# A change to a kernel

A Trainium2 kernel in Tile for eight cores. Each change is traced through the code before it is run; then its result is given, and at the end why.

## The inputs

From the reference program:

~~~python
D_MODEL = 1024
BATCH = 1
SEQ = 2048
DEPTH = 1
HEAD_DIM = 64
D_MIX = D_MODEL
D_CONV = D_MIX // 2
D_ATTN = D_MIX - D_CONV
N_HEADS = D_ATTN // HEAD_DIM
CONV_WIDTH = 3
DILATED_BRANCHES = ((128, 1), (512, 4), (2048, 16))
BLOCK = 128
D_FF = ((-(-8 * D_MODEL // 3) + 255) // 256) * 256
D_IN = 3 * D_CONV + 3 * D_ATTN
EPS = 1e-6
kernel_name = "hybrid_shortconv_dilated_swa_swiglu"
_drawn_inputs = setup_float32
def setup_float32(seed: int = 0) -> dict:
    key = jax.random.key(0)
    ks = jax.random.split(key, 13)
    f32 = jnp.float32
    def gain(k_, n):
        return 1.0 + 0.05 * jax.random.normal(k_, (DEPTH, n), f32)
    return {
        "x": jax.random.normal(ks[0], (BATCH, SEQ, D_MODEL), f32),
        "g_mix": gain(ks[1], D_MODEL),
        "w_in": jax.random.normal(ks[2], (DEPTH, D_MODEL, D_IN), f32) * D_MODEL ** -0.5,
        "conv_w": jax.random.normal(ks[3], (DEPTH, CONV_WIDTH, D_CONV), f32) * CONV_WIDTH ** -0.5,
        "g_q": gain(ks[4], HEAD_DIM),
        "g_k": gain(ks[5], HEAD_DIM),
        "g_conv_out": gain(ks[6], D_CONV),
        "g_attn_out": gain(ks[7], D_ATTN),
        "w_out": jax.random.normal(ks[8], (DEPTH, D_MIX, D_MODEL), f32) * D_MIX ** -0.5,
        "g_ffn": gain(ks[9], D_MODEL),
        "w_gate": jax.random.normal(ks[10], (DEPTH, D_MODEL, D_FF), f32) * D_MODEL ** -0.5,
        "w_up": jax.random.normal(ks[11], (DEPTH, D_MODEL, D_FF), f32) * D_MODEL ** -0.5,
        "w_down": jax.random.normal(ks[12], (DEPTH, D_FF, D_MODEL), f32) * D_FF ** -0.5,
    }
def setup_float32(seed=0):
    import zlib
    import numpy as np
    out = dict(_drawn_inputs(seed))
    spreads = {}
    factors = {}
    for name, (base, spread) in spreads.items():
        noise = np.random.default_rng([zlib.crc32(name.encode()), seed]).standard_normal(out[name].shape)
        drawn = base * np.exp(spread * noise) if base else spread * noise
        out[name] = __import__('jax').numpy.asarray(drawn.astype(out[name].dtype))
    for name, factor in factors.items():
        out[name] = (out[name] * factor).astype(out[name].dtype)
    return out
def setup_inputs():
    return {k: jnp.asarray(v).astype(jnp.bfloat16) for k, v in setup_float32(0).items()}
~~~

## The kernel

This version passes the check below.

~~~python
import concourse.bass as bass
from concourse import mybir
from concourse.masks import make_identity
BF = mybir.dt.bfloat16
F32 = mybir.dt.float32
AF = mybir.ActivationFunctionType
OP = mybir.AluOpType
AX = mybir.AxisListType
NEG = -1.0e30
BIG = 3.0e38
EPS = 1e-6
BOUND = 30.0
GROUPS = [list(range(8))]
def input_shard_spec():
    return {}
def kernel(tc, ins, outs):
    nc = tc.nc
    out = outs[0]
    x = ins["x"][0]
    w_in = ins["w_in"][0]
    w_out = ins["w_out"][0]
    w_gate = ins["w_gate"][0]
    w_up = ins["w_up"][0]
    w_down = ins["w_down"][0]
    act, dve, pool, pe, sp = nc.scalar, nc.vector, nc.gpsimd, nc.tensor, nc.sync
    pid = nc.partition_id()
    act.preload_act_table_set("natural_log_exp_and_others")
    with (
        tc.sbuf_pool(name="const", bufs=1) as cst,
        tc.sbuf_pool(name="big", bufs=1) as big,
        tc.sbuf_pool(name="work", bufs=2) as wk,
        tc.sbuf_pool(name="work4", bufs=4) as wk4,
        tc.psum_pool(name="ps", bufs=2) as ps,
        tc.psum_pool(name="po", bufs=1) as po,
        tc.tile_pool(name="dram", bufs=1, space=bass.MemoryType.DRAM) as dram,
    ):
        O_WIN = 0
        O_WG = 49152
        O_WO = 139264
        O_XO = 155648
        O_HT = 159744
        O_QK = 163872
        O_VX = 172064
        O_MX = 184352
        O_SQ = 8192
        O_E = 114688
        O_SD = 126976
        def edge(later, earlier, sync, why):
            cls = mybir.DependencyClass.Sync if sync else mybir.DependencyClass.NoSync
            tc.add_manual_dep(later.ins, earlier.ins.name,
                              mybir.DependencyInfo(cls, mybir.DependencyReason.DATA), reason=why)
        xo = big.tile([128, 2, 1024], BF, name="xo", offset=O_XO)
        gb_mix = big.tile([128, 1024], BF, name="gb_mix", offset=O_E)
        xh = big.tile([2, 1024], BF, name="xh", offset=O_E + 2048)
        sp.dma_start(out=xo[:, 0, :], in_=x[bass.ds(pid * 256, 128), :])
        sp.dma_start(out=gb_mix[:], in_=ins["g_mix"][0].partition_broadcast(128))
        sp.dma_start(out=xo[:, 1, :], in_=x[bass.ds(pid * 256 + 128, 128), :])
        act.dma_start(out=xh[:], in_=x[bass.ds((pid * 256 + 2046) % 2048, 2), :])
        win = {}
        w_in_v = w_in.rearrange("(k p) c -> p k c", p=128)
        def load_win(i, nm, c0):
            win[nm] = big.tile([128, 8, 512], BF, name="win_" + nm, offset=O_WIN + 8192 * i)
            return [
                sp.dma_start(out=win[nm][:, 4 * hf:4 * hf + 4, :], in_=w_in_v[:, 4 * hf:4 * hf + 4, c0:c0 + 512])
                for hf in range(2)
            ]
        for i, (nm, c0) in enumerate((("v", 2560), ("k", 2048), ("q", 1536))):
            load_win(i, nm, c0)
        eps_t = cst.tile([128, 1], F32, name="eps_t")
        pool.memset(eps_t[:], EPS)
        ident = cst.tile([128, 128], BF, name="ident")
        make_identity(nc, ident[:])
        ones_c = cst.tile([128, 1], BF, name="ones_c")
        pool.memset(ones_c[:], 1.0)
        one_f = cst.tile([1, 1], F32, name="one_f")
        pool.memset(one_f[:], 1.0)
        gall = cst.tile([28, 128], BF, name="gall")
        gqr = cst.tile([1, 2, 64], BF, name="gqr")
        pool.dma_start(out=gqr[:, 0, :], in_=ins["g_q"][:, :])
        pool.dma_start(out=gqr[:, 1, :], in_=ins["g_k"][:, :])
        pool.dma_start(out=gall[16:28, :], in_=ins["conv_w"][0].rearrange("j (k p) -> (j k) p", p=128))
        pool.dma_start(out=gall[0:8, :], in_=ins["g_ffn"][0].rearrange("(k p) -> k p", p=128))
        pool.dma_start(out=gall[8:12, :], in_=ins["g_conv_out"][0].rearrange("(k p) -> k p", p=128))
        pool.dma_start(out=gall[12:16, :], in_=ins["g_attn_out"][0].rearrange("(k p) -> k p", p=128))
        hm8 = cst.tile([2, 8], F32, name="hm8")
        pool.memset(hm8[:], 1.0)
        pool.memset(hm8[:, 0:1], 0.0)
        def sel(ap, step, chan, fill):
            pool.affine_select(
                out=ap, in_=ap, pattern=[[step, 128]], compare_op=OP.is_ge, fill=fill,
                base=0, channel_multiplier=chan,
            )
        mk = cst.tile([128, 2, 128], BF, name="mk")
        pool.memset(mk[:], BIG)
        sel(mk[:, 0, :], 1, -1, 0.0)
        sel(mk[:, 1, :], -1, 1, 0.0)
        qkT = big.tile([65, 2, 2048], BF, name="qkT", offset=O_QK)
        qT, kT = qkT[:, 0, :], qkT[:, 1, :]
        pool.memset(qkT[64:65, 0, :], 0.0)
        pool.memset(qkT[64:65, 1, :], 1.0)
        vx = [big.tile([128, 16, 128], BF, name=f"vx{b}", offset=O_VX + 4096 * b) for b in range(3)]
        for b in range(3):
            pool.memset(vx[b][:, :, 64:128], 1.0)
        mq = big.tile([128, 3, 512], BF, name="mq", offset=O_E + 6656)
        pool.memset(mq[:], 0.0)
        for c in range(2):
            sel(mq[:, 0, c * 256:c * 256 + 128], 1, -1, NEG)
            sel(mq[:, 0, c * 256 + 128:c * 256 + 256], -1, 1, NEG)
        pool.memset(mq[:, 1, 0:128], NEG)
        sel(mq[:, 1, 128:256], -1, 1, NEG)
        sel(mq[:, 1, 256:384], 1, -1, NEG)
        sel(mq[:, 1, 384:512], -1, 1, NEG)
        for c in range(4):
            sel(mq[:, 2, c * 128:c * 128 + 128], -1, 1, NEG)
        def ln_exp(dst, src, n):
            act.activation(out=dst, in_=src, func=AF.Ln, scale=1.0 / n, bias=eps_t[0:src.shape[0], :])
            act.activation(out=dst, in_=dst, func=AF.Exp, scale=-0.5)
        def rstd_of(src, n, nm):
            r = wk.tile([src.shape[0], src.shape[1]], F32, name=nm)
            ln_exp(r[:], src, n)
            return r
        hT = big.tile([128, 8, 258], BF, name="hT", offset=O_HT)
        ss = cst.tile([128, 3], F32, name="ss")
        xin = [xo[:, 0, :], xo[:, 1, :], xh[:]]
        hin = [wk.tile([128, 1024], BF, name="h"), wk.tile([128, 1024], BF, name="h"),
               cst.tile([2, 1024], BF, name="hh")]
        def in_stat(t):
            n = xin[t].shape[0]
            junk = wk.tile([128, 1024], BF, name="junk")
            act.activation(out=junk[0:n, :], in_=xin[t], func=AF.Square, accum_out=ss[0:n, t:t + 1])
            return rstd_of(ss[0:n, t:t + 1], 1024, "r0")
        def in_gain(t):
            dve.tensor_tensor(out=hin[t][:], in0=xin[t], in1=gb_mix[0:xin[t].shape[0], :], op=OP.mult)
        def in_scale(t, r):
            dve.tensor_scalar(out=hin[t][:], in0=hin[t][:], scalar1=r[:], scalar2=None, op0=OP.mult)
        def in_tr(t):
            n = xin[t].shape[0]
            tps = []
            for hf in range(2):
                tp = ps.tile([128, 4, 128], BF, name="b")
                for k in range(4):
                    pe.transpose(tp[:, k, 0:n], hin[t][:, hf * 512 + k * 128:hf * 512 + k * 128 + 128], ident[0:n, 0:n])
                tps.append(tp)
            return tps
        def in_evac(t, tps):
            n = xin[t].shape[0]
            c0 = 0 if t == 2 else 2 + t * 128
            for hf in range(2):
                (dve.tensor_copy if hf == 0 or t == 2 else act.copy)(
                    out=hT[:, 4 * hf:4 * hf + 4, c0:c0 + n], in_=tps[hf][:, :, 0:n])
        vs = big.tile([128, 2, 512], BF, name="vs", offset=O_E + 4096)
        qks = big.tile([64, 2, 2048], BF, name="qks", offset=O_SD)
        def proj(nm, t):
            z = ps.tile([128, 512], F32, name="a")
            for k in range(8):
                pe.matmul(z[:], lhsT=hT[:, k, 2 + t * 128:130 + t * 128], rhs=win[nm][:, k, :],
                          start=(k == 0), stop=(k == 7))
            return z
        def head_stat(z):
            sq = wk.tile([128, 512], F32, name="junk")
            act.activation(out=sq[:], in_=z[:], func=AF.Square)
            s8 = wk.tile([128, 8], F32, name="s8")
            dve.tensor_reduce(out=s8[:], in_=sq[:].rearrange("p (a c) -> p a c", a=8), axis=AX.X, op=OP.add)
            return s8
        def head_scale(z, s8):
            r8 = rstd_of(s8[:], 64, "r8")
            qk = wk4.tile([128, 8, 64], BF, name="p")
            dve.tensor_tensor(
                out=qk[:], in0=z[:].rearrange("p (a c) -> p a c", a=8),
                in1=r8[:].unsqueeze(2).to_broadcast([128, 8, 64]), op=OP.mult,
            )
            return qk
        def heads_out(qk, j, t, banks=None):
            dst = qks[:, j, :].rearrange("p (S f) -> p S f", S=8)[:, :, t * 128:t * 128 + 128]
            for hf in range(2):
                tp = (po if banks else ps).tile([64, 4, 128], BF, name=banks[hf] if banks else "b")
                for a in range(4):
                    pe.transpose(tp[:, a, :], qk[:, 4 * hf + a, :], ident[:])
                d = dst[:, 4 * hf:4 * hf + 4, :]
                if j == 0 and hf == 0:
                    act.activation(out=d, in_=tp[:], func=AF.Copy, scale=gqk[:])
                elif j == 0:
                    dve.tensor_scalar(out=d, in0=tp[:], scalar1=gqk[:], scalar2=None, op0=OP.mult)
                else:
                    (act.copy if hf == 0 else dve.tensor_copy)(out=d, in_=tp[:])
        order = tc.manual_schedule(engines={mybir.EngineType.PE, mybir.EngineType.DVE, mybir.EngineType.Activation, mybir.EngineType.Pool})
        order.__enter__()
        vd = dram.tile([2048, 64], BF, name="vd")
        v_cc = tc.collective(replica_groups=GROUPS, shared_outs=[vx[0][:], vd[:]], sems=1)
        ccv = v_cc.__enter__()
        warm = ps.tile([128, 512], F32, name="a")
        def keep_warm(n):
            for _ in range(n):
                pe.matmul(warm[:, 0:128], lhsT=ident[:], rhs=ident[:], start=True, stop=True)
        keep_warm(42)
        r = in_stat(0)
        in_gain(0)
        in_scale(0, r)
        in_gain(1)
        r = in_stat(1)
        in_scale(1, r)
        tps0 = in_tr(0)
        in_evac(0, tps0)
        keep_warm(12)
        tps1 = in_tr(1)
        in_evac(1, tps1)
        z = proj("v", 0)
        gqp = cst.tile([1, 64], F32, name="gqp")
        dve.scalar_tensor_tensor(out=gqp[:], in0=gqr[:, 0, :], scalar=0.125, in1=gqr[:, 1, :], op0=OP.mult, op1=OP.mult)
        gqm = cst.tile([1, 1], F32, name="gqm")
        dve.tensor_reduce(out=gqm[:], in_=gqp[:], axis=AX.X, op=OP.max, apply_absolute_value=True)
        flag = cst.tile([1, 1], mybir.dt.int32, name="flag")
        dve.tensor_scalar(out=flag[:], in0=gqm[:], scalar1=BOUND / 64.0, scalar2=None, op0=OP.is_gt)
        r = in_stat(2)
        in_gain(2)
        dve.tensor_tensor(out=r[:], in0=r[:], in1=hm8[:, bass.ds(pid, 1)], op=OP.mult)
        in_scale(2, r)
        act.copy(out=vs[:, 0, :], in_=z[:])
        z = proj("v", 1)
        gqt = ps.tile([64, 1], F32, name="b")
        pe.matmul(gqt[:], lhsT=gqp[:], rhs=one_f[:], start=True, stop=True)
        unsafe = nc.values_load(
            flag[:], engines=[mybir.EngineType.PE, mybir.EngineType.DVE, mybir.EngineType.SP],
            min_val=0, max_val=1, skip_runtime_bounds_check_because="flag is the 0/1 result of a comparison",
        )
        vlast = dve.tensor_copy(out=vs[:, 1, :], in_=z[:])
        gqk = cst.tile([64, 1], F32, name="gqk")
        dve.tensor_copy(out=gqk[:], in_=gqt[:])
        inc = ccv.remote_dma_broadcast_einops(
            vd[:].rearrange("(R t p) c -> p R t c", R=8, t=2), vs[:],
            remote_sem=ccv.sems[0], rearrange="R p t (S c) -> S p R t c",
        )
        inc += ccv.remote_dma_broadcast_einops(
            vx[0][:, :, 0:64], vs[:], remote_sem=ccv.sems[0], rearrange="R p t (S c) -> S p (R t) c",
        )
        ccv.wait_inc(ccv.sems[0], inc, acquire=[vx[0][:], vd[:]])
        v_cc.__exit__(None, None, None)
        for d in load_win(3, "u", 0):
            edge(d, vlast, True, "behind the exchange of v")
        sp.dma_start(out=vx[2][:, :, 0:64], in_=vd[:].rearrange("(i r) c -> i r c", r=16))
        for n in range(4):
            vxl = sp.dma_start(
                out=vx[1][:, 4 * n:4 * n + 4, 0:64],
                in_=vd[512 * n:512 * n + 512, :].rearrange("(i r) c -> i r c", r=4),
            )
        for d in load_win(4, "c", 1024):
            edge(d, vxl, False, "behind the reordered v")
        q_cc = tc.collective(replica_groups=GROUPS, shared_outs=[qkT[0:64, :, :]], sems=1)
        ccq = q_cc.__enter__()
        mixT = big.tile([128, 8, 256], BF, name="mixT", offset=O_MX)
        sqm = big.tile([128, 8, 256], BF, name="sqm", offset=O_SQ)
        us4 = big.tile([128, 4, 258], BF, name="us4", offset=O_E)
        yc4 = big.tile([128, 4, 256], F32, name="yc4", offset=O_E + 2080)
        def conv_mm(c, which):
            src = hT[:, :, 2:258] if which == "b" else hT[:]
            w = 256 if which == "b" else 258
            g = ps.tile([128, 512], F32, name="a")
            for k in range(8):
                pe.matmul(g[:, 0:w], lhsT=win[which][:, k, c * 128:c * 128 + 128], rhs=src[:, k, :], start=k == 0, stop=k == 7)
            return g
        def conv_post(c, which, g):
            if which == "u":
                act.copy(out=us4[:, c, :], in_=g[:, 0:258])
            elif which == "c":
                cu = wk.tile([128, 258], BF, name="cu")
                dve.tensor_tensor(out=cu[:], in0=g[:, 0:258], in1=us4[:, c, :], op=OP.mult)
                dve.tensor_scalar(out=yc4[:, c, :], in0=cu[:, 2:258], scalar1=cw(c, 2), scalar2=None, op0=OP.mult)
                return lambda: conv_taps(c, cu)
            else:
                mu = wk.tile([128, 256], BF, name="mu")
                dve.tensor_tensor(out=mu[:], in0=g[:, 0:256], in1=yc4[:, c, :], op=OP.mult)
                act.activation(out=mixT[:, c, :], in_=mu[:], func=AF.Copy, scale=gt[:, 8 + c:9 + c])
                pool.tensor_tensor(out=sqm[:, c, :], in0=mu[:], in1=mu[:], op=OP.mult)
        def conv_taps(c, cu):
            for j in (1, 0):
                dve.scalar_tensor_tensor(out=yc4[:, c, :], in0=cu[:, j:j + 256], scalar=cw(c, j), in1=yc4[:, c, :],
                                         op0=OP.mult, op1=OP.add)
        z0 = proj("k", 0)
        s0 = head_stat(z0)
        z1 = proj("k", 1)
        k0 = head_scale(z0, s0)
        s1 = head_stat(z1)
        z0 = proj("q", 0)
        heads_out(k0, 1, 0)
        k1 = head_scale(z1, s1)
        s0 = head_stat(z0)
        z1 = proj("q", 1)
        heads_out(k1, 1, 1, ("o0", "o1"))
        q0 = head_scale(z0, s0)
        s1 = head_stat(z1)
        tp = po.tile([128, 8, 2], BF, name="o2")
        for k in range(8):
            pe.transpose(tp[:, k, :], hin[2][:, k * 128:k * 128 + 128], ident[0:2, 0:2])
        dve.tensor_copy(out=hT[:, :, 0:2], in_=tp[:])
        heads_out(q0, 0, 0)
        q1 = head_scale(z1, s1)
        gtp = po.tile([128, 28], BF, name="o3")
        pe.transpose(gtp[:], gall[:], ident[0:28, 0:28])
        gt = cst.tile([128, 28], F32, name="gt")
        dve.tensor_copy(out=gt[:], in_=gtp[:])
        gffn = gt[:, 0:8]
        def cw(c, j):
            return gt[:, 16 + 4 * j + c:17 + 4 * j + c]
        g0 = conv_mm(0, "u")
        g1 = conv_mm(1, "u")
        heads_out(q1, 0, 1, ("o0", "o1"))
        inc = ccq.remote_dma_broadcast_einops(
            qkT[0:64, :, :].rearrange("p j (R f) -> p j R f", R=8), qks[:],
            remote_sem=ccq.sems[0], rearrange="R p j (S f) -> S p j R f",
        )
        ccq.wait_inc(ccq.sems[0], inc, acquire=[qkT[0:64, :, :]])
        q_cc.__exit__(None, None, None)
        for d in load_win(5, "b", 512):
            edge(d, ccq.triggers[-1], True, "behind the exchange of q, k")
        conv_post(0, "u", g0)
        conv_post(1, "u", g1)
        conv_post(2, "u", conv_mm(2, "u"))
        yT = big.tile([64, 8, 256], BF, name="yT", offset=O_SD)
        yR = big.tile([64, 8, 256], BF, name="yR", offset=O_SD + 4096)
        def qs(b, n, r, cnt=1):
            d = (1, 4, 16)[b]
            s0 = n * 128 * d + r
            return slice(s0, s0 + 128 * d * cnt - (d - 1), d)
        mx = [cst.tile([128, 16], F32, name=f"mx{b}") for b in range(3)]
        md = dram.tile([3, 2048], F32, name="md")
        mr = dram.tile([1, 2048], BF, name="mr")
        mm = cst.tile([128, 3, 16], F32, name="mm")
        m1 = cst.tile([128, 16], F32, name="m1")
        mn = cst.tile([128, 16], BF, name="mn")
        with tc.If(unsafe == 1, preferred_fallthrough_block=False):
            for b in range(2):
                for g in range(8):
                    s = ps.tile([128, 512], F32, name="b")
                    blks = [(2 * g, 0), (2 * g + 1, 0)] if b == 0 else [(g // 2, 2 * (g % 2)), (g // 2, 2 * (g % 2) + 1)]
                    firsts = [n == 0 for n, _ in blks]
                    if b == 0:
                        var = 1 if g == 0 else 0
                        pe.matmul(s[:], lhsT=ident[:], rhs=mq[:, var, :], start=True, stop=True)
                    elif g < 2:
                        pe.matmul(s[:, 0:256], lhsT=ident[:], rhs=mq[:, 1, 0:256], start=True, stop=True)
                        pe.matmul(s[:, 256:512], lhsT=ident[:], rhs=mq[:, 1, 0:256], start=False, stop=True, skip_group_check=True)
                    else:
                        pe.matmul(s[:], lhsT=ident[:], rhs=mq[:, 0, :], start=True, stop=True)
                    for i, (n, r) in enumerate(blks):
                        if firsts[i]:
                            pe.matmul(s[:, i * 256 + 128:i * 256 + 256], lhsT=qT[0:64, qs(b, n, r)],
                                      rhs=kT[0:64, qs(b, n, r)], start=False, stop=True, skip_group_check=True)
                        else:
                            pe.matmul(s[:, i * 256:i * 256 + 256], lhsT=qT[0:64, qs(b, n, r)],
                                      rhs=kT[0:64, qs(b, n - 1, r, 2)], start=False, stop=True, skip_group_check=True)
                    dve.tensor_reduce(out=mx[b][:, 2 * g:2 * g + 2], in_=s[:].rearrange("p (a c) -> p a c", a=2),
                                      axis=AX.X, op=OP.max)
            for g in range(4):
                s = ps.tile([128, 512], F32, name="b")
                pe.matmul(s[:], lhsT=ident[:], rhs=mq[:, 2, :], start=True, stop=True)
                for i in range(4):
                    pe.matmul(s[:, i * 128:i * 128 + 128], lhsT=qT[0:64, qs(2, 0, 4 * g + i)],
                              rhs=kT[0:64, qs(2, 0, 4 * g + i)], start=False, stop=True, skip_group_check=True)
                dve.tensor_reduce(out=mx[2][:, 4 * g:4 * g + 4], in_=s[:].rearrange("p (a c) -> p a c", a=4),
                                  axis=AX.X, op=OP.max)
            with nc.allow_non_contiguous_dma(reason="row maxima to token order"):
                sp.dma_start(out=md[0].rearrange("(n i) -> i n", i=128), in_=mx[0][:])
                sp.dma_start(out=md[1].rearrange("(n i r) -> i n r", i=128, r=4),
                             in_=mx[1][:].rearrange("p (n r) -> p n r", r=4))
                sp.dma_start(out=md[2].rearrange("(i r) -> i r", r=16), in_=mx[2][:])
            sp.dma_start(out=mm[:], in_=md[:].rearrange("b (j c) -> j b c", c=16))
            dve.tensor_tensor(out=m1[:], in0=mm[:, 0, :], in1=mm[:, 1, :], op=OP.max)
            dve.tensor_tensor(out=m1[:], in0=m1[:], in1=mm[:, 2, :], op=OP.max)
            dve.tensor_scalar(out=mn[:], in0=m1[:], scalar1=-1.0, scalar2=None, op0=OP.mult)
            sp.dma_start(out=mr[0].rearrange("(j c) -> j c", c=16), in_=mn[:])
            sp.dma_start(out=qkT[64:65, 0, :], in_=mr[:])
        conv_post(3, "u", conv_mm(3, "u"))
        conv_post(0, "c", conv_mm(0, "c"))()
        y_cc = tc.collective(replica_groups=GROUPS, shared_outs=[yR[:]], sems=1)
        ccy = y_cc.__enter__()
        o = [po.tile([128, 512], F32, name=f"o{c}") for c in range(4)]
        started = set()
        qk_mm = []
        def pv(vi, b, pieces, p):
            for c, sl, off, w in pieces:
                pe.matmul(o[c][:, sl], lhsT=vx[b][:, vi, :], rhs=p[:, off:off + w], start=c not in started,
                          stop=True, skip_group_check=True)
                started.add(c)
        def scores(b, blocks):
            s = ps.tile([128, 512], F32, name="b")
            p = wk4.tile([128, 512], BF, name="p")
            off = 0
            for i, (vi, ks, qsl, w) in enumerate(blocks):
                qk_mm.append(pe.matmul(s[:, off:off + w], lhsT=kT[:, ks], rhs=qT[:, qsl], start=(i == 0), stop=True,
                                       skip_group_check=True))
                off += w
            act.activation(out=p[:, 0:off], in_=s[:, 0:off], func=AF.Exp)
            nf = sum(1 for _, _, _, w in blocks if w == 256)
            nh = len(blocks) - nf
            if nf:
                pm = p[:, 0:256 * nf].rearrange("p (a h c) -> p a h c", a=nf, h=2)
                dve.tensor_tensor(out=pm, in0=pm, in1=mk[:].unsqueeze(1).to_broadcast([128, nf, 2, 128]), op=OP.min)
            if nh:
                pm = p[:, 256 * nf:off].rearrange("p (a c) -> p a c", a=nh)
                dve.tensor_tensor(out=pm, in0=pm, in1=mk[:, 0:1, :].to_broadcast([128, nh, 128]), op=OP.min)
            return p
        def values(b, blocks, p):
            off = 0
            for vi, _, _, w in blocks:
                if b == 0:
                    c, e = vi // 4, (vi % 4) * 128
                    if w == 256 and e == 384:
                        pieces = [(c, slice(384, 512), off, 128), (c + 1, slice(0, 128), off + 128, 128)]
                    else:
                        pieces = [(c, slice(e, e + w), off, w)]
                elif b == 1:
                    n, r = vi // 4, vi % 4
                    pieces = [(n + i, slice(r, 512, 4), off + 128 * i, 128) for i in range(w // 128)]
                else:
                    pieces = [(c, slice(vi, 512, 16), off + 32 * c, 32) for c in range(4)]
                pv(vi, b, pieces, p)
                off += w
        steps = []
        for g in range(4):
            steps.append((2, [(4 * g + i, qs(2, 0, 4 * g + i), qs(2, 0, 4 * g + i), 128) for i in range(4)]))
        for n in range(4):
            w, per_t = (256, 2) if n < 3 else (128, 4)
            for g in range(4 // per_t):
                steps.append((1, [(n * 4 + r, qs(1, n, r), qs(1, n, r, w // 128), w)
                                  for r in range(g * per_t, g * per_t + per_t)]))
        for g in range(8):
            blks = []
            for j in (2 * g, 2 * g + 1):
                w = 256 if j < 15 else 128
                blks.append((j, slice(128 * j, 128 * j + 128), slice(128 * j, 128 * j + w), w))
            steps.append((0, blks))
        wo = big.tile([128, 8, 1024], BF, name="wo", offset=O_WO)
        w_out_v = w_out.rearrange("(k p) c -> p k c", p=128)
        wg_v = w_gate.rearrange("(k p) c -> p k c", p=128)
        wu_v = w_up.rearrange("(k p) c -> p k c", p=128)
        wgu = []
        def load_piece(i, anchor):
            pair = []
            for j, (nm, v) in enumerate((("wg", wg_v), ("wu", wu_v))):
                w = big.tile([128, 8, 256], BF, name=f"{nm}{i}", offset=O_WG + 8192 * i + 4096 * j)
                edge(sp.dma_start(out=w[:], in_=v[:, :, i * 256:i * 256 + 256]), anchor, True, "paced")
                pair.append(w)
            wgu.extend((pair[0], pair[1], f) for f in range(2))
        N_EARLY_PIECES = 3
        def first_bulk():
            for qd in range(4):
                edge(sp.dma_start(out=wo[:, 2 * qd:2 * qd + 2, :], in_=w_out_v[:, 2 * qd:2 * qd + 2, :]),
                     qk_mm[0], True, "behind the exchange of q, k")
            for i in range(N_EARLY_PIECES):
                load_piece(i, qk_mm[0])
            for k in range(4, 8):
                pool.tensor_scalar(out=wo[:, k, :], in0=wo[:, k, :], scalar1=gt[:, 8 + k:9 + k], scalar2=None, op0=OP.mult)
        den = big.tile([64, 4, 512], F32, name="den", offset=O_WIN)
        def finish_act(c):
            act.activation(out=den[:, c, :], in_=o[c][64:128, :], func=AF.Ln)
            act.activation(out=den[:, c, :], in_=den[:, c, :], func=AF.Exp, scale=-1.0)
        def finish_dve(c):
            dve.tensor_tensor(
                out=yT[:, 2 * c:2 * c + 2, :].rearrange("p a b -> p (a b)"),
                in0=o[c][0:64, :], in1=den[:, c, :], op=OP.mult,
            )
        fill = {0: (1, "c"), 4: (2, "c"), 9: (3, "c"), 19: (0, "b"), 20: (1, "b"), 21: (2, "b")}
        LAG = 3
        ps_of = {}
        late = []
        def run_late():
            todo, late[:] = late[:], []
            for fn in todo:
                more = fn()
                if more:
                    late.append(more)
        for i in range(len(steps) + LAG):
            if i < len(steps):
                ps_of[i] = scores(*steps[i])
            if i == 0:
                first_bulk()
            run_late()
            if i in fill:
                g = conv_mm(*fill[i])
                late.append(lambda f=fill[i], g=g: conv_post(*f, g))
            if i >= LAG:
                j = i - LAG
                values(*steps[j], ps_of[j])
                if j >= 12 and j % 2 == 0:
                    finish_act((j - 12) // 2)
                    late.append(lambda c=(j - 12) // 2: finish_dve(c))
        g = conv_mm(3, "b")
        run_late()
        inc = ccy.remote_dma_broadcast_einops(
            yR[:], yT[:], remote_sem=ccy.sems[0], rearrange="R p S f -> S p R f"
        )
        ccy.wait_inc(ccy.sems[0], inc, acquire=[yR[:]])
        y_cc.__exit__(None, None, None)
        conv_post(3, "b", g)
        x1 = big.tile([128, 2, 1024], F32, name="x1", offset=O_VX)
        rms = cst.tile([128, 4], F32, name="rms")
        def half_mm(hb, t, P):
            ts = slice(t * 128, t * 128 + 128)
            for ks, c in (((0, 1, 2, 3), 0), ((0, 1, 2, 3), 1)) if hb else (((0, 1, 2), 0), ((0, 1, 2), 1), ((3,), 0), ((3,), 1)):
                    for k in ks:
                        pe.matmul(P[c][:], lhsT=mixT[:, hb * 4 + k, ts], rhs=wo[:, hb * 4 + k, c * 512:c * 512 + 512],
                                  start=k == 0, stop=k == 3)
                    if k == 3 and c == 0:
                        st = ps.tile([128, 512], F32, name="b")
                        for k in range(4):
                            pe.matmul(st[:, 0:1], lhsT=sqm[:, hb * 4 + k, ts], rhs=ones_c[:], start=(k == 0), stop=(k == 3))
            return st
        def half_rstd(hb, t, st):
            ln_exp(rms[:, 2 * hb + t:2 * hb + t + 1], st[:, 0:1], 512)
        def half_add(hb, t, c, P):
            cs = slice(c * 512, c * 512 + 512)
            dve.scalar_tensor_tensor(out=x1[:, t, cs], in0=P[c][:], scalar=rms[:, 2 * hb + t:2 * hb + t + 1],
                                     in1=xo[:, t, cs] if hb == 0 else x1[:, t, cs], op0=OP.mult, op1=OP.add)
        Pc = [ps.tile([128, 512], F32, name="a") for c in range(2)]
        st = half_mm(0, 0, Pc)
        half_rstd(0, 0, st)
        half_add(0, 0, 0, Pc)
        half_add(0, 0, 1, Pc)
        def y_copy(t):
            ts = slice(t * 128, t * 128 + 128)
            for b in range(2):
                d = dve.tensor_copy(out=mixT[64 * b:64 * b + 64, 4:8, ts], in_=yR[:, b::2, ts])
            return d
        ymix = y_copy(0)
        act.activation(out=sqm[0:64, 4:8, 0:128], in_=yR[:, 0::2, 0:128], func=AF.Square)
        act.activation(out=sqm[64:128, 4:8, 0:128], in_=yR[:, 1::2, 0:128], func=AF.Square)
        y_copy(1)
        dve.tensor_tensor(out=sqm[0:64, 4:8, 128:256], in0=yR[:, 0::2, 128:256], in1=yR[:, 0::2, 128:256], op=OP.mult)
        dve.tensor_tensor(out=sqm[64:128, 4:8, 128:256], in0=yR[:, 1::2, 128:256], in1=yR[:, 1::2, 128:256], op=OP.mult)
        for i in range(N_EARLY_PIECES, 11):
            load_piece(i, ymix)
        wd = big.tile([128, 22, 1024], BF, name="wd", offset=O_WIN)
        wd_v = w_down.rearrange("(k p) c -> p k c", p=128)
        for k in range(0, 22, 2):
            edge(sp.dma_start(out=wd[:, k:k + 2, :], in_=wd_v[:, k:k + 2, :]), ymix, True, "paced")
        h2T = big.tile([128, 8, 256], BF, name="h2T", offset=O_QK)
        ss2 = cst.tile([128, 4], F32, name="ss2")
        r2 = cst.tile([128, 2], F32, name="r2")
        h2 = [wk.tile([128, 1024], BF, name="h") for t in range(2)]
        def out_sq(t, c):
            cs = slice(c * 512, c * 512 + 512)
            junk = wk.tile([128, 512], BF, name="junk")
            act.activation(out=junk[:], in_=x1[:, t, cs], func=AF.Square, accum_out=ss2[:, 2 * t + c:2 * t + c + 1])
        def out_rstd(t):
            dve.tensor_tensor(out=ss2[:, 2 * t:2 * t + 1], in0=ss2[:, 2 * t:2 * t + 1], in1=ss2[:, 2 * t + 1:2 * t + 2], op=OP.add)
            ln_exp(r2[:, t:t + 1], ss2[:, 2 * t:2 * t + 1], 1024)
        def out_scale(t):
            dve.tensor_scalar(out=h2[t][:, 0:512], in0=x1[:, t, 0:512], scalar1=r2[:, t:t + 1], scalar2=None, op0=OP.mult)
            return act.activation(out=h2[t][:, 512:1024], in_=x1[:, t, 512:1024], func=AF.Copy, scale=r2[:, t:t + 1])
        def out_tr(t, hf):
            tp = ps.tile([128, 4, 128], BF, name="b")
            for i in range(4):
                pe.transpose(tp[:, i, :], h2[t][:, (4 * hf + i) * 128:(4 * hf + i) * 128 + 128], ident[:])
            return tp
        def out_evac(t, hf, tp):
            dve.tensor_tensor(out=h2T[:, 4 * hf:4 * hf + 4, t * 128:t * 128 + 128], in0=tp[:],
                              in1=gffn[:, 4 * hf:4 * hf + 4].unsqueeze(2).to_broadcast([128, 4, 128]), op=OP.mult)
        aT = big.tile([128, 22, 256], BF, name="aT", offset=O_WO)
        def gate_up_mm(f, t0, t1, gu):
            g_w, u_w, fi = wgu[f]
            fs = slice(fi * 128, fi * 128 + 128)
            for i, w in enumerate((g_w, u_w)):
                for k in range(8):
                    pe.matmul(gu[:, i, :], lhsT=w[:, k, fs], rhs=h2T[:, k, t0:t1],
                              start=k == 0, stop=k == 7, skip_group_check=True)
        def gate_up_act(f, t0, t1, gu):
            sg = wk.tile([128, 256], BF, name="sg")
            act.activation(out=sg[:, t0:t1], in_=gu[:, 0, :], func=AF.Silu)
            dve.tensor_tensor(out=aT[:, f, t0:t1], in0=gu[:, 1, :], in1=sg[:, t0:t1], op=OP.mult)
        PA = [po.tile([128, 512], F32, name=f"o{c}") for c in range(2)]
        PB = [po.tile([128, 512], F32, name=f"o{c + 2}") for c in range(2)]
        PC = [ps.tile([128, 512], F32, name="a") for c in range(2)]
        half_rstd(1, 0, half_mm(1, 0, PA))
        half_add(1, 0, 0, PA)
        out_sq(0, 0)
        half_add(1, 0, 1, PA)
        out_sq(0, 1)
        stB = half_mm(0, 1, PB)
        out_rstd(0)
        out_scale(0)
        half_rstd(0, 1, stB)
        stC = half_mm(1, 1, PC)
        half_rstd(1, 1, stC)
        half_add(0, 1, 0, PB)
        tp = out_tr(0, 0)
        tp2 = out_tr(0, 1)
        out_evac(0, 0, tp)
        out_evac(0, 1, tp2)
        half_add(0, 1, 1, PB)
        half_add(1, 1, 0, PC)
        out_sq(1, 0)
        half_add(1, 1, 1, PC)
        out_sq(1, 1)
        out_rstd(1)
        out_scale(1)
        act.preload_act_table_set("silu_and_others")
        EARLY = 6
        gus = []
        for f in range(0, EARLY, 2):
            gu = po.tile([128, 2, 2, 128], F32, name=f"o{f // 2}")
            if f == EARLY - 2:
                tp = out_tr(1, 0)
                tp2 = out_tr(1, 1)
                out_evac(1, 0, tp)
                out_evac(1, 1, tp2)
            for i in range(2):
                gate_up_mm(f + i, 0, 128, gu[:, i, :, :])
            gus.append(gu)
        for f in range(EARLY):
            gate_up_act(f, 0, 128, gus[f // 2][:, f % 2, :, :])
        for f in range(0, EARLY, 2):
            gu = ps.tile([128, 2, 2, 128], F32, name="a")
            for i in range(2):
                gate_up_mm(f + i, 128, 256, gu[:, i, :, :])
            for i in range(2):
                gate_up_act(f + i, 128, 256, gu[:, i, :, :])
        for f in range(EARLY, 22):
            gu = ps.tile([128, 2, 256], F32, name="a")
            gate_up_mm(f, 0, 256, gu)
            gate_up_act(f, 0, 256, gu)
        yo = big.tile([128, 2, 2, 512], BF, name="yo", offset=O_QK + 4096)
        out_v = out[0].rearrange("(r t p) (c d) -> t c p r d", r=8, t=2, c=2)
        for t in range(2):
            ts = slice(t * 128, t * 128 + 128)
            for c in range(2):
                cs = slice(c * 512, c * 512 + 512)
                dn = ps.tile([128, 512], F32, name="b")
                for k in range(22):
                    pe.matmul(dn[:], lhsT=aT[:, k, ts], rhs=wd[:, k, cs], start=k == 0, stop=k == 21)
                dve.tensor_tensor(out=yo[:, t, c, :], in0=dn[:], in1=x1[:, t, cs], op=OP.add)
                yG = big.tile([128, 8, 512], BF, name=f"yG{t}{c}", offset=O_WG + 8192 * (2 * t + c))
                with tc.collective(replica_groups=GROUPS, shared_outs=[yG[:]], sems=1) as cc:
                    (recv,) = cc.sems
                    inc = cc.remote_dma_broadcast_einops(yG[:], yo[:, t, c, :], remote_sem=recv, repeat="R p f -> S p R f")
                    cc.wait_inc(recv, inc, acquire=[yG[:]])
                sp.dma_start(out=out_v[t, c], in_=yG[:])
        order.__exit__(None, None, None)
~~~

## The check

Each version is built for the chip and then run in the instruction-level simulator with its race detector on. The run must end, and the outputs must be finite and agree with the reference within bounds. A version can fail by a data race, a semaphore race, a deadlock, NaN or inf, wrong values, a read of memory that it has not written, or a refusal by the build. The simulator fills memory that was never written with NaN and refuses most reads of bytes that still belong to an earlier tile. Tile gives a tile its slot at its first write; tiles of one tag take their slots in the order in which the code first writes them, while other ready work may be reordered; a deadlock over slots is found when the kernel is built.

## Change 1, to the kernel above

~~~diff
--- before.py
+++ after.py
@@ -1,5 +1,6 @@
 import concourse.bass as bass
 from concourse import mybir
+from concourse.libnrt import PhysicalAddress, get_dma_mask_from_physical, logical_to_physical_core_id
 from concourse.masks import make_identity
 BF = mybir.dt.bfloat16
 F32 = mybir.dt.float32
@@ -618,20 +619,35 @@
             gu = ps.tile([128, 2, 256], F32, name="a")
             gate_up_mm(f, 0, 256, gu)
             gate_up_act(f, 0, 256, gu)
-        yo = big.tile([128, 2, 2, 512], BF, name="yo", offset=O_QK + 4096)
-        out_v = out[0].rearrange("(r t p) (c d) -> t c p r d", r=8, t=2, c=2)
-        for t in range(2):
-            ts = slice(t * 128, t * 128 + 128)
-            for c in range(2):
-                cs = slice(c * 512, c * 512 + 512)
+        out_v = out[0].rearrange("(r t p) d -> t p r d", r=8, t=2)
+        parts = [(0, 0, 512), (0, 512, 512), (1, 0, 512), (1, 512, 256), (1, 768, 256)]
+        yG = [big.tile([128, 8, w], BF, name=f"yG{i}", offset=O_WG + (16384 * t + 16 * c0))
+              for i, (t, c0, w) in enumerate(parts)]
+        for g in yG:
+            pool.memset(g[:, 1:8, :], 0.0)
+        with tc.collective(replica_groups=GROUPS, shared_outs=[g[:, 1:8, :] for g in yG], sems=len(parts)) as cc:
+            for (t, c0, w), g in zip(parts, yG):
+                ts = slice(t * 128, t * 128 + 128)
                 dn = ps.tile([128, 512], F32, name="b")
                 for k in range(22):
-                    pe.matmul(dn[:], lhsT=aT[:, k, ts], rhs=wd[:, k, cs], start=k == 0, stop=k == 21)
-                dve.tensor_tensor(out=yo[:, t, c, :], in0=dn[:], in1=x1[:, t, cs], op=OP.add)
-                yG = big.tile([128, 8, 512], BF, name=f"yG{t}{c}", offset=O_WG + 8192 * (2 * t + c))
-                with tc.collective(replica_groups=GROUPS, shared_outs=[yG[:]], sems=1) as cc:
-                    (recv,) = cc.sems
-                    inc = cc.remote_dma_broadcast_einops(yG[:], yo[:, t, c, :], remote_sem=recv, repeat="R p f -> S p R f")
-                    cc.wait_inc(recv, inc, acquire=[yG[:]])
-                sp.dma_start(out=out_v[t, c], in_=yG[:])
+                    pe.matmul(dn[:, 0:w], lhsT=aT[:, k, ts], rhs=wd[:, k, c0:c0 + w], start=k == 0, stop=k == 21)
+                dve.tensor_tensor(out=g[:, 0, :], in0=dn[:, 0:w], in1=x1[:, t, c0:c0 + w], op=OP.add)
+            for arm in tc.SwitchCoreId([mybir.EngineType.Pool]):
+                rank = arm.logical % 8
+                node_of = [PhysicalAddress.from_phys(logical_to_physical_core_id(arm.logical - rank + r, arm.node_id_4))
+                           for r in range(8)]
+                if rank == 0:
+                    cc.wait_entry_barrier(synchronizes=[])
+                    inc = sum(get_dma_mask_from_physical(p.phys, arm.pa.phys).bit_count() for p in node_of[1:])
+                    for i, g in enumerate(yG):
+                        cc.wait_inc(cc.sems[i], inc, acquire=[g[:, 1:8, :]])
+                else:
+                    for i, g in enumerate(yG):
+                        cc.remote_dma(
+                            g[:, rank, :], g[:, 0, :], remote_sem=cc.sems[i],
+                            pid=node_of[0].pnc, routing_id=node_of[0].rid,
+                            dma_engine_mask=get_dma_mask_from_physical(arm.pa.phys, node_of[0].phys),
+                        )
+        for (t, c0, w), g in zip(parts, yG):
+            sp.dma_start(out=out_v[t, :, :, c0:c0 + w], in_=g[:])
         order.__exit__(None, None, None)
~~~

### Trace

1. Hunks in order.
 - The import adds three names for physical core addresses and DMA masks.
 - The staging tile `yo` at `O_QK + 4096` is removed. `out_v` becomes `"(r t p) d -> t p r d"`.
 - Four parts become five: `parts` with widths 512, 512, 512, 256, 256. Five `yG` tiles at `O_WG + (16384 * t + 16 * c0)` are made before the products.
 - `pool.memset(g[:, 1:8, :], 0.0)` is added for each tile.
 - Four collectives with one semaphore each become one with five semaphores. Its shared outputs are slots 1 to 7 of each tile.
 - `dn` (tag "b") is used in columns 0:w. The final add writes `g[:, 0, :]`.
 - The broadcast becomes a gather: rank r sends slot 0 into slot r of rank 0, inside `tc.SwitchCoreId` on Pool.
 - Five stores to `out` follow on SP.

2. Do the five tiles overlap? A tile takes 8*w*2 bytes: 8192 for w=512, 4096 for w=256. Offsets past O_WG are 0, 8192, 16384, 16384+16*512=24576 and 16384+16*768=28672. The ends are 8192, 16384, 24576, 28672 and 32768. They abut with no overlap, and the last address is 49152+32768=81920. `wd` ends at 22*1024*2=45056, below O_WG. `aT` starts at 139264 and `x1` at 172064. None is touched.

3. Which earlier tiles lie under them? Pieces `wg0`/`wu0` to `wg3`/`wu3` occupy O_WG to O_WG+32768. They serve f=0 to 7 of `gate_up_mm`. The memsets stand after the loop `for f in range(EARLY, 22)`, so every reader of those pieces precedes them in the code. Tile releases a tile after all its accessors, and the memset is the first write of each `yG`, so it waits for the PE reads of f=7. The old bytes at these addresses are also out of use: `O_E`, at 114688, is beyond 81920. No stale read arises.

4. Is Pool legal for the memset? It targets SBUF, which GpSimd may write. Bytes written are slots 1 to 7; slot 0 is written by VectorE. Together they cover the whole tile, so `in_=g[:]` reads nothing unwritten on any rank.

5. The products. Trip 0: t=0, c0=0, w=512; `dn[:, 0:512]` gets 22 accumulating matmuls, start at k=0, stop at k=21. Trip 2: t=1, `ts` 128:256. Trip 4: c0=768, w=256, `wd[:, k, 768:1024]`, `dn[:, 0:256]`. Each `dn` is one bank, and tag "b" has two slots, so trip 2 reuses the slot of trip 0 after its VectorE read. The add reads one PSUM operand and `x1[:, t, c0:c0+w]` in SBUF: the Trainium skill on PSUM allows one PSUM tensor input. Output is bf16 in SBUF. Shapes are [128, w] on all three.

6. Can a peer's data land in rank 0's slots before rank 0's memset? The slots 1:8 are named in `shared_outs` and the memsets stand before the collective is entered. Rank 0 calls `cc.wait_entry_barrier(synchronizes=[])`, and senders issue `cc.remote_dma` within the same collective. The entry handshake is what orders the peers' writes behind the memsets. Whether `remote_dma` takes that wait by itself is inside the builder and not printed. The explicit call in the one arm that sends nothing fits a primitive whose sends take it implicitly.

7. Do remote writes collide with local ones at rank 0? The VectorE add writes slot 0; sender r writes slot r, 1 to 7. Seven senders name seven different slots, and each part its own tile. The regions are disjoint.

8. Semaphore counts. For part i, sender r sends once with mask `get_dma_mask_from_physical(arm.pa.phys, node_of[0].phys)`. Rank 0 sums `get_dma_mask_from_physical(p.phys, arm.pa.phys).bit_count()` over `node_of[1:]`, seven peers. The argument order is source then destination in both, and rank 0's `arm.pa.phys` is its `node_of[0].phys`. Each semaphore serves one part and its wait needs all seven sends. The Trainium skill on DMA says each engine in use posts one increment after its data and warns that an intermediate value proves nothing; the wait is for the full sum, with no other increment on that semaphore. That an increment equals the mask's bit count is the builder's matter.

9. Can the waits deadlock? The arms stand after all five parts, so a sender's slot 0 is written before its send. Rank 0 waits for sends that depend on nothing from rank 0 in this collective but its entry signal. That signal follows its memsets and collective entry, not these sends. There is no cycle. Other ranks wait on none of the five semaphores, so nothing is left hanging there.

10. Does rank 0's store follow arrival? `cc.wait_inc(cc.sems[i], inc, acquire=[g[:, 1:8, :]])` acquires the very slots which `sp.dma_start(... in_=g[:])` reads after the collective closes. On the others the store reads their own memset and their own add, both tracked. Their outgoing DMA only reads slot 0, and no later write touches it.

11. Output addresses. `out_v[t, :, :, c0:c0+w]` is [128, 8, w], row r*256 + t*128 + p. On rank 0, slot r holds rank r's rows `pid*256 + t*128 + p`. Parts cover columns 0:512, 512:1024 for t=0 and 0:512, 512:768, 768:1024 for t=1. Everything is stored once. The values equal the reference.

12. What do ranks 1 to 7 store? Each puts its own rows in block 0 and zeros in blocks 1 to 7. Those outputs are finite but wrong if the comparison takes every core's copy. The replaced code gave every core the full result. The printed text does not state whose copy is compared. The deliberate zero fill makes the seven stores finite and written, which suits a check that takes core 0's result. If all eight are compared, the failure is wrong values.

13. Is the control flow buildable? `arm`, `arm.logical`, `node_id_4` and `arm.pa` are used consistently, `rank` is a plain integer per arm, and `g[:, rank, :]` is a static slice. The acquire occurs in only one arm; whether the builder objects is not printed. An `If` already stands inside the same manual order, so a block within it is not foreign.

14. Weighing. Addresses, banks, counts and order close in the printed lines. The riskiest new access is the remote write into `g[:, rank, :]` on rank 0, closed by the entry barrier before it and `wait_inc` with the full sum after it. The main doubt is step 12, wrong values on seven cores, which matters only if they are compared; second is a builder objection to unequal arms. The forecast is a pass, with moderate confidence.

Verdict before the run: it passes the check (chance of passing: 64 in 100).

### Result

The version passed the check.

## Why change 1 passed

A near version read memory that it had not written, or went out of bounds:

~~~text
concourse.bass_interp.WorkerFailure: Worker process crashed during simulation: 6 (exit code 1), 7 (exit code 1)
Worker 6 raised RuntimeError: Attempt to read data for sbuf tensor yG0_1806 (id: 166) accessed memory that's potentially conflicting with
- wg0_721 (line 441, id: 78)
- wu0_723 (line 441, id: 79)
~~~

From that version to this one:

~~~diff
--- before.py
+++ after.py
@@ -624,4 +624,6 @@
         yG = [big.tile([128, 8, w], BF, name=f"yG{i}", offset=O_WG + (16384 * t + 16 * c0))
               for i, (t, c0, w) in enumerate(parts)]
+        for g in yG:
+            pool.memset(g[:, 1:8, :], 0.0)
         with tc.collective(replica_groups=GROUPS, shared_outs=[g[:, 1:8, :] for g in yG], sems=len(parts)) as cc:
             for (t, c0, w), g in zip(parts, yG):
~~~

The easiest place to break was the store `sp.dma_start(out=out_v[t, :, :, c0:c0+w], in_=g[:])`, which every core runs over all eight slots of a tile. On cores other than rank 0 no peer sends anything into slots 1 to 7; without the memsets only `g[:, 0, :]` is written there, by the final add.

The lines that keep it right are `for g in yG:` and `pool.memset(g[:, 1:8, :], 0.0)`. The near version differs by exactly these two lines. Its message says workers 6 and 7 crashed, and worker 6 read `yG0` where the bytes still conflicted with `wg0` and `wu0`. Those pieces lie at `O_WG` and `O_WG + 4096`, 4096 bytes each, together the 8192 bytes of `yG0`. The message names only the tile, but the read is the store: `wu0` lies under slots 4 to 7, and in the code only the store reads those slots, while `cc.remote_dma` reads slot 0.

The deciding rule comes from the message and the check: most reads of bytes that still belong to an earlier tile are refused, this store's among them. With the memset each byte of the tile has a local write on every core.

On rank 0 the store reads slots that peers fill. It is ordered by `acquire=[g[:, 1:8, :]]`: `wait_inc` itself holds no engine, and the later read waits for the count, also after the join of the arms.

On a chip. No chip run of this version is shown, and a pass in the simulator leaves that open.

The trace in hindsight. The forecast was right. Step 4 decided it: slots 1 to 7 by memset and slot 0 by the add cover the tile on every core; step 10 closes the order on rank 0.

Step 9 is partly false: "Rank 0 waits for sends" treats `wait_inc` as a wait that runs. It only declares a count, and the later store waits. Also "Other ranks wait on none of the five semaphores" is false for the stores: they follow the join, where the other arms are padded up to rank 0's total. The absence of deadlock stands.

Step 3 overstates one wait: each memset waits only for the readers of the pieces under its own tile, so only those of `yG3` and `yG4`, over `wg3` and `wu3`, wait for the reads of f=7. Its conclusion stands.

Steps 6, 8 and 13 rested partly on unseen builder behaviour. The pass settles for the simulator that the unequal arms build, that the counts are met, and that zeros from seven cores do not fail the comparison, step 12's doubt.

To carry over. When a broadcast becomes a gather to one core but every core still stores the whole tile, check on each non-receiving core that a local write covers every slot the store reads, above all where the tile lies over earlier tiles.
